# A change to a kernel

A Trainium2 kernel in Tile for eight cores. Each change is traced through the code before it is run; then its result is given, and at the end why.

## The inputs

From the reference program:

~~~python
D_MODEL = 1024
BATCH = 1
SEQ = 256
DEPTH = 1
DEC_BATCH = 1
DEC_SEQ = 2048
PAST_LEN = 128
CONV_WIDTH = D_MODEL // 2
CONV_GROUPS = 8
CONV_TAPS = 3
N_HEADS = 8
QK_NOPE_DIM = 64
QK_ROPE_DIM = 32
V_HEAD_DIM = 64
ATTN_WIDTH = N_HEADS * V_HEAD_DIM
Q_LORA_RANK = 384
KV_LORA_RANK = 256
MIX_WIDTH = CONV_WIDTH + ATTN_WIDTH
ROPE_THETA = 10000.0
Q_BLOCK = 128
NORM_EPS = 1e-6
SPLIT_SIZES = (CONV_WIDTH, CONV_WIDTH, CONV_WIDTH, CONV_WIDTH,
               Q_LORA_RANK, KV_LORA_RANK, QK_ROPE_DIM, ATTN_WIDTH)
IN_WIDTH = 4 * CONV_WIDTH + Q_LORA_RANK + KV_LORA_RANK + QK_ROPE_DIM + ATTN_WIDTH
kernel_name = "hymba_shortconv_mla_sandwich_encoder"
_drawn_inputs = setup_float32
def setup_float32(seed: int = 0) -> dict:
    key = jax.random.key(0)
    ks = jax.random.split(key, 12)
    f32 = jnp.float32
    nrm = lambda k, shp, scale: (jax.random.normal(k, shp, f32) * scale)
    return {
        "x_prompt": nrm(ks[0], (BATCH, SEQ, D_MODEL), 1.0),
        "x_sample": nrm(ks[1], (DEC_BATCH, DEC_SEQ, D_MODEL), 1.0),
        "norm_pre": 1.0 + nrm(ks[2], (DEPTH, D_MODEL), 0.02),
        "w_in": nrm(ks[3], (DEPTH, D_MODEL, IN_WIDTH), D_MODEL ** -0.5),
        "conv_w": nrm(ks[4], (DEPTH, CONV_TAPS, CONV_WIDTH), CONV_TAPS ** -0.5),
        "q_norm": 1.0 + nrm(ks[5], (DEPTH, Q_LORA_RANK), 0.02),
        "w_uq": nrm(ks[6], (DEPTH, Q_LORA_RANK, N_HEADS * (QK_NOPE_DIM + QK_ROPE_DIM)), Q_LORA_RANK ** -0.5),
        "kv_norm": 1.0 + nrm(ks[7], (DEPTH, KV_LORA_RANK), 0.02),
        "w_ukv": nrm(ks[8], (DEPTH, KV_LORA_RANK, N_HEADS * (QK_NOPE_DIM + V_HEAD_DIM)), KV_LORA_RANK ** -0.5),
        "w_out": nrm(ks[9], (DEPTH, MIX_WIDTH, D_MODEL), MIX_WIDTH ** -0.5),
        "norm_post": 1.0 + nrm(ks[10], (DEPTH, D_MODEL), 0.02),
    }
def setup_float32(seed=0):
    import zlib
    import numpy as np
    out = dict(_drawn_inputs(seed))
    spreads = {}
    factors = {'q_norm': 8.0, 'kv_norm': 8.0, 'norm_post': 4.123}
    for name, (base, spread) in spreads.items():
        noise = np.random.default_rng([zlib.crc32(name.encode()), seed]).standard_normal(out[name].shape)
        drawn = base * np.exp(spread * noise) if base else spread * noise
        out[name] = __import__('jax').numpy.asarray(drawn.astype(out[name].dtype))
    for name, factor in factors.items():
        out[name] = (out[name] * factor).astype(out[name].dtype)
    return out
def setup_inputs():
    return {k: jnp.asarray(v).astype(jnp.bfloat16) for k, v in setup_float32(0).items()}
~~~

## The kernel

This version passes the check below.

~~~python
import math
import numpy as np
import concourse.bass as bass
import concourse.tile as tile
from concourse.libnrt import PhysicalAddress, get_dma_mask_from_physical, logical_to_physical_core_id
from concourse import mybir
F32 = mybir.dt.float32
F16 = mybir.dt.float16
BF = mybir.dt.bfloat16
AF = mybir.ActivationFunctionType
ALU = mybir.AluOpType
AX = mybir.AxisListType
ENG = mybir.EngineType
D = 1024
NT = 292
NK = 290
PO = 258
H = 8
EPS = 1e-6
GROUPS = [list(range(8))]
def input_shard_spec():
    return {}
def _tables():
    inv = 1.0 / (10000.0 ** (np.arange(0, 32, 2, dtype=np.float32) / 32.0))
    tab = np.ones((8, 128, 2 * NT + 1), np.float32)
    for r in range(8):
        pos = np.zeros(NT, np.float32)
        pos[1:257] = r * 256 + np.arange(256)
        pos[259:291] = r * 32 + np.arange(32)
        ang = (pos[None, :] * inv[:, None].astype(np.float32)).astype(np.float32)
        c, s = np.cos(ang), np.sin(ang)
        for j in range(4):
            tab[r, 32 * j : 32 * j + 32, 0:NT] = np.concatenate([c, c])
            tab[r, 32 * j : 32 * j + 32, NT : 2 * NT] = np.concatenate([-s, s])
        if r == 0:
            tab[r, 35, 2 * NT] = 0.0
            tab[r, 1, 2 * NT] = 0.0
        if r == 7:
            tab[r, 0, 2 * NT] = 0.0
            tab[r, 34, 2 * NT] = 0.0
    return tab
def kernel(tc: tile.TileContext, ins: dict, outs: list) -> None:
    nc = tc.nc
    tab_d = nc.inline_tensor(_tables(), name="rope_tab")
    with (
        tc.sbuf_pool(name="cst", bufs=1) as cst,
        tc.sbuf_pool(name="wk", bufs=2) as wk,
        tc.psum_pool(name="ps", bufs=1) as ps,
        tc.manual_schedule(engines={ENG.PE, ENG.Activation, ENG.DVE, ENG.Pool, ENG.SP}),
    ):
        _body(tc, nc, ins, outs, tab_d, cst, wk, ps)
def _body(tc, nc, ins, outs, tab_d, cst, wk, ps):
    xs, xp = ins["x_sample"], ins["x_prompt"]
    w_in, w_uq, w_ukv, w_out = ins["w_in"], ins["w_uq"], ins["w_ukv"], ins["w_out"]
    y_p, y_s = outs
    state = {}
    def S():
        return ps.tile([128, 2, 512], F32, name="pS", tag="S", bufs=2)
    def Tt(dt=F32, shape=None):
        return ps.tile(shape or [128, 512], dt, name="pT", tag="T", bufs=2)
    def M(j, dt=F32, shape=None):
        return ps.tile(shape or [128, 512], dt, name=f"pM{j}", tag=f"M{j}")
    x_sb = [cst.tile([128, D], BF, name=f"x{i}") for i in range(3)]
    xpo = cst.tile([32, D], BF, name="xpo")
    rows = cst.tile([25, 128], BF, name="rows")
    tab = cst.tile([128, 2 * NT + 1], F32, name="tab")
    ident = cst.tile([128, 128], F16, name="ident")
    ident_b = cst.tile([128, 128], BF, name="ident_b")
    warm = cst.tile([128, 512], BF, name="warm", tag="cv")
    ones256 = cst.tile([128, 128], BF, name="ones256")
    ones128 = cst.tile([128, 128], BF, name="ones128")
    lnc = cst.tile([128, 1], F32, name="lnc")
    def wtile(n, name):
        return cst.tile([128, 8, n], BF, name=name, tag=name)
    wkv, wql = wtile(288, "wkv"), wtile(384, "wql")
    wza, wzc, wu, wc, wb = (wtile(512, nm) for nm in ("wza", "wzc", "wu", "wc", "wb"))
    wukv = cst.tile([128, 2, 1024], BF, name="wukv", tag="wukv")
    wuq = cst.tile([128, 3, 768], BF, name="wuq", tag="wuq")
    wo = cst.tile([128, 8, D], BF, name="wo")
    gpost = cst.tile([128, D], BF, name="gpost")
    def wload(eng, t, c0, c1):
        eng.dma_start(t[:], w_in[0, :, c0:c1].rearrange("(k p) c -> p k c", p=128))
    nc.vector.memset(warm[:], 0.0)
    nc.scalar.preload_act_table_set("natural_log_exp_and_others")
    nc.gpsimd.dma_start(rows[0:8, :], ins["norm_pre"][0].rearrange("(k p) -> k p", p=128))
    nc.gpsimd.dma_start(rows[8:11, :], ins["q_norm"][0].rearrange("(k p) -> k p", p=128))
    nc.gpsimd.dma_start(rows[11:13, :], ins["kv_norm"][0].rearrange("(k p) -> k p", p=128))
    nc.gpsimd.dma_start(rows[13:25, :], ins["conv_w"][0].rearrange("t (k p) -> (t k) p", p=128))
    pid = nc.partition_id([ENG.SP])
    pid_a = nc.partition_id([ENG.Activation])
    nc.sync.dma_start(x_sb[0][:], xs[0, bass.ds(pid * 256, 128), :])
    nc.scalar.dma_start(x_sb[1][:], xs[0, bass.ds(pid_a * 256 + 128, 128), :])
    nc.sync.dma_start(x_sb[2][2:34, :], xp[0, bass.ds(pid * 32, 32), :])
    wload(nc.scalar, wkv, 2432, 2720)
    nc.sync.dma_start(x_sb[2][0:1, :], xs[0, bass.ds((pid * 256 + 256) % 2048, 1), :])
    nc.sync.dma_start(x_sb[2][35:36, :], xs[0, bass.ds((pid * 256 + 2047) % 2048, 1), :])
    nc.sync.dma_start(x_sb[2][1:2, :], xp[0, bass.ds((pid * 32 + 255) % 256, 1), :])
    nc.sync.dma_start(x_sb[2][34:35, :], xp[0, bass.ds((pid * 32 + 32) % 256, 1), :])
    nc.sync.dma_start(tab[:], tab_d[bass.ds(pid, 1), :, :].rearrange("o p t -> (o p) t"))
    nc.sync.dma_start(wukv[:], w_ukv[0].rearrange("(k p) c -> p k c", p=128))
    wload(nc.sync, wql, 2048, 2432)
    nc.sync.dma_start(wuq[:], w_uq[0].rearrange("(k p) c -> p k c", p=128))
    wload(nc.sync, wza, 2720, 3232)
    wload(nc.sync, wzc, 1536, 2048)
    nc.sync.dma_start(xpo[:], xp[0, bass.ds(pid * 32, 32), :])
    nc.gpsimd.memset(ident[:], 0.0)
    nc.gpsimd.affine_select(
        out=ident[:], in_=ident[:], compare_op=ALU.not_equal, fill=1.0, base=0, pattern=[[-1, 128]], channel_multiplier=1
    )
    nc.vector.tensor_copy(ident_b[:], ident[:])
    nc.vector.memset(ones256[:], 1.0 / 256)
    nc.vector.memset(ones128[:], 1.0 / 128)
    nc.vector.memset(lnc[:], 0.5 * math.log(3.0) - 0.5 * math.log(96.0))
    KT = cst.tile([97, H, NK], F16, name="KT")
    V = cst.tile([128, 2, H, 65], BF, name="V")
    Vp = cst.tile([32, H, 65], BF, name="Vp")
    latkv = cst.tile([128, 2, 388], F16, name="latkv")
    sqkv = cst.tile([128, 2, NT], BF, name="sqkv")
    wkp = cst.tile([128, 8, 128], BF, name="wkp", tag="wkp")
    wk_c = cst.tile([128, 2, 512], BF, name="wk_c")
    wqn = cst.tile([128, 3, 512], BF, name="wqn", tag="wqn")
    wqp = cst.tile([128, 3, 2, 256], BF, name="wqp", tag="wqp")
    nc.vector.memset(latkv[:, :, NT:388], 0.0)
    nc.gpsimd.memset(wkp[:, :, 64:128], 0.0)
    nc.gpsimd.memset(KT[96:97, :, :], 1.0)
    nc.gpsimd.memset(V[:, :, :, 64:65], 1.0)
    nc.gpsimd.memset(Vp[:, :, 64:65], 1.0)
    nc.gpsimd.tensor_copy(wkp[:, :, 0:32], wkv[:, :, 256:288])
    nc.gpsimd.tensor_copy(wkp[:, :, 32:48], wkv[:, :, 272:288])
    nc.gpsimd.tensor_copy(wkp[:, :, 48:64], wkv[:, :, 256:272])
    for k in range(2):
        nc.gpsimd.tensor_copy(
            wk_c[:, k, :].rearrange("p (h d) -> p h d", d=64),
            wukv[:, k, :].rearrange("p (h e) -> p h e", e=128)[:, :, 0:64],
        )
    for k in range(3):
        src = wuq[:, k, :].rearrange("p (h e) -> p h e", e=96)
        pe = wqp[:, k, 0, :].rearrange("p (h e) -> p h e", e=32)
        sw = wqp[:, k, 1, :].rearrange("p (h e) -> p h e", e=32)
        nc.gpsimd.tensor_copy(pe, src[:, :, 64:96])
        nc.gpsimd.tensor_copy(sw[:, :, 0:16], src[:, :, 80:96])
        nc.gpsimd.tensor_copy(sw[:, :, 16:32], src[:, :, 64:80])
    for k in range(3):
        src = wuq[:, k, :].rearrange("p (h e) -> p h e", e=96)
        nc.gpsimd.tensor_copy(wqn[:, k, :].rearrange("p (h d) -> p h d", d=64), src[:, :, 0:64])
    pw = M(1)
    def spin(n):
        for _ in range(n):
            nc.tensor.matmul(pw[:], warm[:, 0:128], warm[:], start=True, stop=True)
    hT = cst.tile([128, 8, NT], F16, name="hT", tag="hT")
    scal = cst.tile([128, 25], F32, name="scal")
    sq_junk = cst.tile([128, D], BF, name="sq_junk")
    sq_junk2 = cst.tile([128, D], BF, name="sq_junk2", tag="gz")
    ss3 = [cst.tile([128, 1], F32, name=f"ssx{i}") for i in range(3)]
    ln3 = [cst.tile([128, 1], F32, name=f"lnx{i}") for i in range(3)]
    rs3 = [cst.tile([128, 1], F32, name=f"rsx{i}") for i in range(3)]
    dg3 = [cst.tile([128, 128], F16, name=f"dg{i}", tag=f"y{i}0") for i in range(3)]
    sizes = (128, 128, 36)
    def x_rstd(i):
        n = sizes[i]
        nc.scalar.activation(ln3[i][:n, :], ss3[i][:n, :], AF.Ln, scale=1.0 / D, bias=EPS)
        nc.scalar.activation(rs3[i][:n, :], ln3[i][:n, :], AF.Exp, scale=-0.5)
    def x_sq(i):
        n = sizes[i]
        nc.scalar.activation(sq_junk[:n, :], x_sb[i][:n, :], AF.Square, accum_out=ss3[i][:n, :])
    def x_diag(i):
        n = sizes[i]
        if i == 2:
            nc.vector.tensor_mul(rs3[i][:n, :], rs3[i][:n, :], tab[:n, 2 * NT : 2 * NT + 1])
        nc.vector.tensor_scalar_mul(dg3[i][:n, :n], ident[:n, :n], rs3[i][:n, 0:1])
    def x_t(i):
        n = sizes[i]
        pt = S()[:].rearrange("p a (b t) -> p (a b) t", t=128)
        for k in range(8):
            nc.tensor.matmul(
                pt[:, k, 0:n], x_sb[i][:n, k * 128 : (k + 1) * 128], dg3[i][:n, :n], start=True, stop=True
            )
        return pt
    def g_mul(dst, src, k0, k1):
        gb = scal[:, k0:k1].unsqueeze(2)
        nc.vector.tensor_tensor(dst, src, gb.to_broadcast(list(dst.shape)), ALU.mult)
    spin(10)
    pr = M(0, BF, [128, 32])
    nc.tensor.transpose(pr[:, 0:25], rows[:, :], ident_b[0:25, 0:25])
    nc.vector.scalar_tensor_tensor(
        sq_junk2[:], x_sb[1][:], 1.0, x_sb[1][:], ALU.mult, ALU.mult, accum_out=ss3[1][:]
    )
    nc.vector.tensor_copy(scal[:], pr[:, 0:25])
    x_sq(0)
    x_rstd(0)
    x_rstd(1)
    x_diag(0)
    pt = x_t(0)
    spin(2)
    x_diag(1)
    g_mul(hT[:, :, 1:129], pt, 0, 8)
    pt = x_t(1)
    spin(3)
    x_sq(2)
    x_rstd(2)
    x_diag(2)
    g_mul(hT[:, 0:4, 129:257], pt[:, 0:4, :], 0, 4)
    for k in range(4, 8):
        nc.scalar.activation(hT[:, k, 129:257], pt[:, k, :], AF.Copy, scale=scal[:, k : k + 1])
    pt = x_t(2)
    g_mul(hT[:, :, 257:292], pt[:, :, 0:35], 0, 8)
    g_mul(hT[:, :, 0:1], pt[:, :, 35:36], 0, 8)
    def proj(out, w, c):
        for k in range(8):
            nc.tensor.matmul(out, w[:, k, c * 128 : (c + 1) * 128], hT[:, k, :], start=(k == 0), stop=(k == 7))
    def proj2(w, jj):
        p = S()
        for e in range(2):
            proj(p[:, e, 0:NT], w, 2 * jj + e)
        return p
    rk = cst.tile([128, NT], F32, name="rk")
    mq = cst.tile([128, NT], F32, name="mq")
    latq = cst.tile([128, 3, NT], F16, name="latq")
    sqq = cst.tile([128, 3, NT], BF, name="sqq")
    kr = cst.tile([32, 2, NT], F32, name="kr")
    kpe = cst.tile([32, NT], F16, name="kpe")
    pkv = S()
    for k in range(2):
        proj(pkv[:, k, 0:NT], wkv, k)
    nc.scalar.activation(sqkv[:], pkv[:, :, 0:NT], AF.Square)
    pkp = M(0)
    proj(pkp[:, 0:NT], wkp, 0)
    nc.vector.tensor_tensor(kr[:, 0, :], pkp[0:32, 0:NT], tab[0:32, 0:NT], ALU.mult)
    nc.vector.tensor_tensor(kr[:, 1, :], pkp[32:64, 0:NT], tab[32:64, NT : 2 * NT], ALU.mult)
    pss = M(1)
    for k in range(2):
        nc.tensor.matmul(pss[:, 0:NT], ones256[:], sqkv[:, k, :], start=(k == 0), stop=(k == 1))
    nc.scalar.activation(rk[:], pss[:, 0:NT], AF.Ln, bias=EPS)
    nc.scalar.activation(rk[:], rk[:], AF.Exp, scale=-0.5)
    pqs = [Tt()[:, 0:NT], Tt()[:, 0:NT]]
    for k in range(2):
        proj(pqs[k], wql, k)
        nc.scalar.activation(sqq[:, k, :], pqs[k], AF.Square)
    for k in range(2):
        nc.vector.scalar_tensor_tensor(
            latkv[:, k, 0:NT], pkv[:, k, 0:NT], scal[:, 11 + k : 12 + k], rk[:], ALU.mult, ALU.mult
        )
    nc.vector.tensor_tensor(kpe[:], kr[:, 0, :], kr[:, 1, :], ALU.add)
    nc.vector.tensor_copy(KT[64:96, :, :], kpe[:, 1 : 1 + NK].unsqueeze(1).to_broadcast([32, H, NK]))
    def k_up(jj):
        pk = S()
        for j2 in range(2):
            j = 2 * jj + j2
            for k in range(2):
                nc.tensor.matmul(
                    pk[:, j2, 0:NT], wk_c[:, k, j * 128 : (j + 1) * 128], latkv[:, k, 0:NT],
                    start=(k == 0), stop=(k == 1),
                )
        nc.vector.tensor_copy(KT[0:64, 4 * jj : 4 * jj + 3 : 2, :], pk[0:64, :, 1 : 1 + NK])
        nc.scalar.activation(KT[0:64, 4 * jj + 1 : 4 * jj + 4 : 2, :], pk[64:128, :, 1 : 1 + NK], AF.Copy)
    def v_up(j, p):
        o = (1, 129, 259)[j]
        for k in range(2):
            nc.tensor.matmul(
                p[:, :], latkv[:, k, o : o + 128],
                wukv[:, k, :].rearrange("p (h e) -> p h e", e=128)[:, :, 64:128],
                start=(k == 0), stop=(k == 1),
            )
    k_up(0)
    k_up(1)
    pqs.append(M(0)[:, 0:NT])
    proj(pqs[2], wql, 2)
    nc.scalar.activation(sqq[:, 2, :], pqs[2], AF.Square)
    pza = S()
    proj(pza[:, 0, 0:NT], wza, 0)
    pssq = M(1)
    for k in range(3):
        nc.tensor.matmul(pssq[:, 0:NT], ones128[:], sqq[:, k, :], start=(k == 0), stop=(k == 2))
    nc.scalar.activation(mq[:], pssq[:, 0:NT], AF.Ln, bias=3 * EPS)
    nc.scalar.activation(mq[:], mq[:], AF.Exp, scale=-0.5, bias=lnc[:, 0:1])
    for k in range(3):
        nc.vector.scalar_tensor_tensor(
            latq[:, k, :], pqs[k], scal[:, 8 + k : 9 + k], mq[:], ALU.mult, ALU.mult
        )
    proj(pza[:, 1, 0:NT], wza, 1)
    gz = cst.tile([128, 4, NT], BF, name="gz", tag="gz")
    gc = cst.tile([128, 4, NT], BF, name="gc")
    nc.scalar.activation(gz[:, 0:2, :], pza[:, :, 0:NT], AF.Silu)
    QT = cst.tile([97, H, NK], F16, name="QT")
    rab = cst.tile([128, 2, 2, NT], F16, name="rab", tag="rab")
    ra, rb = rab[:, 0], rab[:, 1]
    mixT = cst.tile([128, 8, NK], BF, name="mixT")
    cu = cst.tile([128, 4, NT], BF, name="cu", tag="wkp")
    cv = cst.tile([128, 4, NK], BF, name="cv", tag="cv")
    u_sb = cst.tile([128, 4, NT], BF, name="u_sb")
    def q_pe(e, dst, t0):
        p = S()
        for j in range(2):
            for k in range(3):
                nc.tensor.matmul(
                    p[:, j, 0:NT], wqp[:, k, e, j * 128 : j * 128 + 128], latq[:, k, :], start=(k == 0), stop=(k == 2)
                )
        nc.vector.tensor_tensor(
            dst, p[:, :, 0:NT], tab[:, t0 : t0 + NT].unsqueeze(1).to_broadcast([128, 2, NT]), ALU.mult
        )
    def q_nope(jj):
        p = S()
        for j2 in range(2):
            j = 2 * jj + j2
            for k in range(3):
                nc.tensor.matmul(
                    p[:, j2, 0:NT], wqn[:, k, j * 128 : j * 128 + 128], latq[:, k, :], start=(k == 0), stop=(k == 2)
                )
        nc.vector.tensor_copy(QT[0:64, 4 * jj : 4 * jj + 3 : 2, :], p[0:64, :, 1 : 1 + NK])
        nc.scalar.activation(QT[0:64, 4 * jj + 1 : 4 * jj + 4 : 2, :], p[64:128, :, 1 : 1 + NK], AF.Copy)
    def gate(w, dst, jj):
        p = proj2(w, jj)
        nc.scalar.activation(dst[:, 2 * jj : 2 * jj + 2, :], p[:, :, 0:NT], AF.Silu)
    def conv_u(j):
        p = Tt()
        proj(p[:, 0:NT], wu, j)
        nc.scalar.activation(u_sb[:, j, :], p[:, 0:NT], AF.Copy)
    def conv_c(j):
        p = S()
        proj(p[:, 0, 0:NT], wc, j)
        wt = [scal[:, 13 + 4 * t + j : 14 + 4 * t + j] for t in range(3)]
        nc.vector.tensor_tensor(cu[:, j, :], p[:, 0, 0:NT], u_sb[:, j, :], ALU.mult)
        nc.vector.tensor_scalar_mul(cv[:, j, :], cu[:, j, 0:NK], wt[0])
        nc.vector.scalar_tensor_tensor(cv[:, j, :], cu[:, j, 1 : 1 + NK], wt[1], cv[:, j, :], ALU.mult, ALU.add)
        nc.vector.scalar_tensor_tensor(cv[:, j, :], cu[:, j, 2 : 2 + NK], wt[2], cv[:, j, :], ALU.mult, ALU.add)
        nc.gpsimd.tensor_mul(cv[:, j, :], cv[:, j, :], gc[:, j, 1 : 1 + NK])
    def conv_b(j):
        p = S()
        proj(p[:, 0, 0:NT], wb, j)
        nc.vector.tensor_tensor(mixT[:, j, :], p[:, 0, 1 : 1 + NK], cv[:, j, :], ALU.mult)
    gate(wza, gz, 1)
    q_pe(0, ra, 0)
    q_pe(1, rb, NT)
    for h in range(H):
        sl = slice(32 * (h % 4), 32 * (h % 4) + 32)
        nc.vector.tensor_tensor(
            QT[64:96, h, :], ra[sl, h // 4, 1 : 1 + NK], rb[sl, h // 4, 1 : 1 + NK], ALU.add
        )
    pv01 = S()
    v_up(0, pv01[:, 0])
    v_up(1, pv01[:, 1])
    nc.scalar.activation(V[:, :, :, 0:64], pv01[:].rearrange("p b (h d) -> p b h d", d=64), AF.Copy)
    pv2 = S()
    v_up(2, pv2[:, 0])
    nc.vector.tensor_copy(Vp[:, :, 0:64], pv2[0:32, 0, :].rearrange("p (h d) -> p h d", d=64))
    KTa = cst.tile([97, 8, H, NK], F16, name="KTa")
    Va = cst.tile([128, 8, 2, H, 65], BF, name="Va")
    Vpa = cst.tile([128, 2, H, 65], BF, name="Vpa")
    with tc.collective(replica_groups=GROUPS, shared_outs=[KTa[:], Va[:], Vpa[:]], sems=2) as cc:
        n = cc.remote_dma_broadcast_einops(
            KTa[:].rearrange("p r h t -> p r (h t)"), KT[:].rearrange("p h t -> p (h t)"),
            remote_sem=cc.sems[0], repeat="R p f -> S p R f",
        )
        wload(nc.gpsimd, wu, 0, 512)
        m = cc.remote_dma_broadcast_einops(
            Va[:].rearrange("p r b h d -> p r (b h d)"), V[:].rearrange("p b h d -> p (b h d)"),
            remote_sem=cc.sems[1], repeat="R p f -> S p R f",
        )
        m += cc.remote_dma_broadcast_einops(
            Vpa[:].rearrange("p a h d -> p a (h d)"), Vp[:].rearrange("p h d -> p (h d)"),
            remote_sem=cc.sems[1], repeat="R (a p) f -> S (R p) a f", sizes={"a": 2},
        )
        wload(nc.gpsimd, wc, 1024, 1536)
        wload(nc.gpsimd, wb, 512, 1024)
        nc.gpsimd.dma_start(wo[:], w_out[0].rearrange("(k p) c -> p k c", p=128))
        nc.gpsimd.dma_start(gpost[:], ins["norm_post"][0].partition_broadcast(128))
        cc.wait_inc(cc.sems[0], n, acquire=[KTa[:]])
        cc.wait_inc(cc.sems[1], m, acquire=[Va[:], Vpa[:]])
    q_nope(0)
    gate(wzc, gc, 0)
    q_nope(1)
    units = [(b, h) for b in range(2) for h in range(H)]
    att_all = cst.tile([128, 3, 512], BF, name="att_all", tag="wukv")
    att = [att_all[:, 0], att_all[:, 1]]
    att_p = att_all[0:32, 2]
    PTa = cst.tile([128, 2, 16, 128], BF, name="PTa", tag="wza")
    PTb = cst.tile([128, 16, 128], BF, name="PTb", tag="wql")
    PTs = [PTa[:, 0], PTa[:, 1], PTb[:]]
    PT = {}
    om = [M(j) for j in range(2)]
    def s_pass(i, c):
        b, h = units[i]
        if c == 0:
            state[i] = wk.tile([128, 2], F32, name="nm2", bufs=4)
        nm2 = state[i]
        p = S()
        for e in range(2):
            r = 4 * c + 2 * e
            nc.tensor.matmul(
                p[:, e, :], QT[0:96, h, b * 128 : b * 128 + 128], KTa[0:96, r : r + 2, h, 0:256],
                start=True, stop=True,
            )
        nc.vector.tensor_reduce(
            nm2[:, c : c + 1], p[:].rearrange("p a b -> p (a b)"), AX.X, ALU.max, negate=True
        )
        if c == 1:
            nm = wk.tile([128, 1], F16, name="nm", bufs=4)
            nc.vector.tensor_tensor(nm[:], nm2[:, 0:1], nm2[:, 1:2], ALU.min)
            state[i] = nm
    def row(i):
        b, h = units[i]
        pm = om[1 - (max(i - 2, 0) // 4) % 2][:, 384:512]
        nc.tensor.matmul(pm, state[i][:, 0:1].to_broadcast([128, 128]), ident[:], start=True, stop=True)
        nc.scalar.activation(QT[96:97, h, b * 128 : b * 128 + 128], pm[96:97, :], AF.Copy)
    def st_pass(i, c):
        b, h = units[i]
        pt = PTs[i % 3]
        PT[i] = pt
        p = Tt()
        for e in range(4):
            kt = 4 * c + e
            r, hf = kt // 2, kt % 2
            nc.tensor.matmul(
                p[:, e * 128 : e * 128 + 128], KTa[0:97, r, h, hf * 128 : hf * 128 + 128],
                QT[0:97, h, b * 128 : b * 128 + 128], start=True, stop=True,
            )
        nc.scalar.activation(
            pt[:, 4 * c : 4 * c + 4, :], p[:].rearrange("p (k q) -> p k q", q=128), AF.Exp
        )
    def pv(i, half):
        b, h = units[i]
        hh = h % 4
        o, pt = om[(i // 4) % 2][:, 0:260].rearrange("p (h d) -> p h d", d=65), PT[i]
        for kt in range(8 * half, 8 * half + 8):
            nc.tensor.matmul(
                o[:, hh, :], pt[:, kt, :], Va[:, kt // 2, kt % 2, h, :], start=(kt == 0), stop=(kt == 15)
            )
        if hh == 3 and half == 1:
            rc = wk.tile([128, 4], F32, name="rc")
            nc.vector.reciprocal(rc[:], o[:, :, 64])
            nc.vector.tensor_tensor(
                att[b][:, (h - 3) * 64 : (h + 1) * 64].rearrange("p (h d) -> p h d", d=64),
                o[:, :, 0:64], rc[:].unsqueeze(2).to_broadcast([128, 4, 64]), ALU.mult,
            )
    def att_t(b, g):
        pm = ps.tile([128, 2, 128], BF, name="pA", tag="T" if (b, g) == (1, 1) else "S", bufs=2)
        for e in range(2):
            c = 2 * g + e
            nc.tensor.transpose(pm[:, e, :], att[b][:, c * 128 : (c + 1) * 128], ident_b[:])
        nc.vector.tensor_tensor(
            mixT[:, 4 + 2 * g : 6 + 2 * g, b * 128 : b * 128 + 128], pm[:],
            gz[:, 2 * g : 2 * g + 2, 1 + b * 128 : 129 + b * 128], ALU.mult,
        )
    KTp = cst.tile([97, 2, H, 128], F16, name="KTp", tag="wuq")
    for a in range(2):
        nc.gpsimd.tensor_copy(
            KTp[:, a, :, :].rearrange("p h (r t) -> p h r t", t=16),
            KTa[:, :, :, PO + a * 16 : PO + a * 16 + 16].rearrange("p r h t -> p h r t"),
        )
    pst = {}
    def p_s():
        p = S()[:, 0]
        for h in range(H):
            nc.tensor.matmul(
                p[(h % 4) * 32 : (h % 4) * 32 + 32, (h // 4) * 256 : (h // 4) * 256 + 256],
                QT[0:96, h, PO : PO + 32], KTa[0:96, :, h, PO : PO + 32],
                start=True, stop=True, tile_position=(0, (h % 4) * 32), skip_group_check=True,
            )
        nm = cst.tile([128, 2], F16, name="nmp")
        nc.vector.tensor_reduce(nm[:], p.rearrange("p (g k) -> p g k", g=2), AX.X, ALU.max, negate=True)
        pst["nm"] = nm
    def p_row():
        pm = Tt()
        for g in range(2):
            nc.tensor.matmul(
                pm[:, g * 128 : g * 128 + 128], pst["nm"][:, g : g + 1].to_broadcast([128, 128]), ident[:],
                start=True, stop=True,
            )
        nc.scalar.activation(
            QT[96:97, :, PO : PO + 32], pm[96:97, 0:256].rearrange("p (h q) -> p h q", q=32), AF.Copy
        )
    def p_st():
        p = Tt()
        for a in range(2):
            for h in range(H):
                i = a * 8 + h
                nc.tensor.matmul(
                    p[:, i * 32 : i * 32 + 32], KTp[0:97, a, h, :],
                    QT[0:97, h, PO : PO + 32], start=True, stop=True,
                )
        ptp = cst.tile([128, 16, 32], BF, name="ptp")
        nc.scalar.activation(ptp[:], p[:].rearrange("p (k q) -> p k q", q=32), AF.Exp)
        pst["pt"] = ptp
    def p_pv():
        p = S()
        for h in range(H):
            for a in range(2):
                nc.tensor.matmul(
                    p[0:32, h // 4, (h % 4) * 65 : (h % 4) * 65 + 65], pst["pt"][:, a * 8 + h, :],
                    Vpa[:, a, h, :], start=(a == 0), stop=(a == 1),
                )
        rc = cst.tile([32, 2, 4], F32, name="rcp")
        ov = p[0:32, :, 0:260].rearrange("p g (h d) -> p g h d", d=65)
        nc.vector.reciprocal(rc[:], ov[:, :, :, 64])
        for g in range(2):
            nc.vector.tensor_tensor(
                att_p[:, g * 256 : g * 256 + 256].rearrange("p (h d) -> p h d", d=64),
                ov[:, g, :, 0:64], rc[:, g, :].unsqueeze(2).to_broadcast([32, 4, 64]), ALU.mult,
            )
    def p_t():
        pm = ps.tile([128, 4, 32], BF, name="pA", tag="S", bufs=2)
        for c in range(4):
            nc.tensor.transpose(pm[:, c, :], att_p[:, c * 128 : (c + 1) * 128], ident_b[0:32, 0:32])
        nc.vector.tensor_tensor(
            mixT[:, 4:8, PO : PO + 32], pm[:], gz[:, :, PO + 1 : PO + 33], ALU.mult
        )
    Y = [[cst.tile([128, 512], BF, name=f"Y{i}{e}", tag=f"y{i}{e}") for e in range(2)] for i in range(3)]
    Ya = [
        [cst.tile([128, 8, 512], BF, name=f"Ya{i}{e}", tag=(("wu", "wc"), ("wb", "wzc"))[i][e]) for e in range(2)]
        for i in range(2)
    ]
    Ya2 = cst.tile([128, 2, D], BF, name="Ya2", tag="hT")
    po = {}
    yt = [cst.tile([128, D], BF, name=f"yt{i}", tag=("wqn", "wqp", "rab")[i]) for i in range(3)]
    def out_mm(i, e, ks):
        n, o = ((128, 0), (128, 128), (32, PO))[i]
        if i not in po:
            p = S()
            po[i] = [p[:, 0], p[:, 1]]
        for k in ks:
            nc.tensor.matmul(
                po[i][e][:n, :], mixT[:, k, o : o + n], wo[:, k, e * 512 : e * 512 + 512],
                start=(k == 0), stop=(k == 7),
            )
    def out_sq(i, e):
        n = (128, 128, 32)[i]
        if e == 0:
            state["ss", i] = wk.tile([128, 2], F32, name="ss2")
        nc.scalar.activation(
            sq_junk[:n, e * 512 : e * 512 + 512], po[i][e][:n, :], AF.Square, accum_out=state["ss", i][:n, e : e + 1]
        )
    def out_norm(i):
        n = (128, 128, 32)[i]
        ss, p = state["ss", i], po[i]
        s1 = wk.tile([128, 1], F32, name="ss")
        lnv = wk.tile([128, 1], F32, name="lnv")
        rstd = wk.tile([128, 1], F32, name="rstd")
        nc.vector.tensor_tensor(s1[:n, :], ss[:n, 0:1], ss[:n, 1:2], ALU.add)
        nc.scalar.activation(lnv[:n, :], s1[:n, :], AF.Ln, scale=1.0 / D, bias=EPS)
        nc.scalar.activation(rstd[:n, :], lnv[:n, :], AF.Exp, scale=-0.5)
        t = yt[i]
        xin = x_sb[i] if i < 2 else xpo
        for e in range(2):
            es = slice(e * 512, e * 512 + 512)
            nc.vector.scalar_tensor_tensor(t[:n, es], p[e][:n, :], rstd[:n, 0:1], gpost[:n, es], ALU.mult, ALU.mult)
            nc.vector.tensor_tensor(Y[i][e][:n, :], t[:n, es], xin[:n, es], ALU.add)
    n = len(units)
    extra = {}
    for i, f in enumerate(
        [(conv_u, 0), (conv_u, 1), (conv_c, 0), (conv_c, 1), (conv_u, 2), (conv_b, 0), (conv_c, 2), (conv_u, 3),
         (conv_b, 1), (conv_c, 3), (conv_b, 2), (conv_b, 3)]
    ):
        extra[i] = f
    def unit(i):
        late = (0, 1)[i - n + 2] if i >= n - 2 else None
        st_pass(i, 0)
        if i == n - 1:
            out_sq(0, 0)
            out_sq(0, 1)
            out_norm(0)
        if i + 2 < n:
            s_pass(i + 2, 0)
        st_pass(i, 1)
        if i + 1 < n and i % 4 != 1:
            row(i + 1)
        if i >= 1:
            pv(i - 1, 0)
        if late is not None:
            out_mm(late, 0, range(6 if late else 8))
        if i in extra:
            extra[i][0](extra[i][1])
        st_pass(i, 2)
        if i + 1 < n and i % 4 == 1:
            row(i + 1)
        if i + 2 < n:
            s_pass(i + 2, 1)
        if i >= 1:
            pv(i - 1, 1)
        st_pass(i, 3)
        if late is not None:
            out_mm(late, 1, range(6 if late else 8))
        if i in (5, 9, 13):
            att_t(units[i - 2][0], units[i - 2][1] // 4)
        if i == 4:
            p_s()
        if i == 5:
            p_row()
        if i == 6:
            p_st()
        if i == 7:
            p_pv()
        if i == 8:
            p_t()
    s_pass(0, 0)
    s_pass(0, 1)
    gate(wzc, gc, 1)
    nc.scalar.preload_act_table_set("natural_log_exp_and_others")
    s_pass(1, 0)
    s_pass(1, 1)
    row(0)
    for i in range(12):
        unit(i)
    shared = [t[:] for y in Ya for t in y] + [Ya2[:]]
    with tc.collective(replica_groups=GROUPS, shared_outs=shared, sems=5) as cc2:
        for i in range(12, n):
            unit(i)
        pv(n - 1, 0)
        pv(n - 1, 1)
        out_mm(2, 0, range(4))
        att_t(1, 1)
        out_mm(2, 0, (4, 5))
        for e in range(2):
            out_mm(1, e, (6, 7))
            out_sq(1, e)
        out_norm(1)
        out_mm(2, 0, (6, 7))
        out_mm(2, 1, range(8))
        out_sq(2, 0)
        out_sq(2, 1)
        out_norm(2)
        ys = y_s[0].rearrange("(r b p) d -> b p r d", b=2, p=128)
        store = nc.sync.dma_start
        pieces = ((0, 0, 0), (0, 1, 1), (1, 0, 2), (1, 1, 3), (2, 0, 4), (2, 1, 4))
        for arm in tc.SwitchCoreId([ENG.Pool, ENG.SP]):
            rank = arm.logical % 8
            phys = [
                logical_to_physical_core_id(arm.logical - rank + r, arm.node_id_4, trn_type="TRN2") for r in range(8)
            ]
            masks = [get_dma_mask_from_physical(p, phys[0]) for p in phys]
            if rank == 0:
                inc = [0] * 5
                for r in range(1, 8):
                    for _, _, sem in pieces:
                        inc[sem] += bin(masks[r]).count("1")
                cc2.wait_entry_barrier(synchronizes=shared)
                for i, e, sem in pieces:
                    es = slice(e * 512, e * 512 + 512)
                    if i < 2:
                        store(ys[i, :, 0, es], Y[i][e][:])
                        cc2.wait_inc(cc2.sems[sem], inc[sem], acquire=[Ya[i][e][:]])
                        store(ys[i, :, 1:8, es], Ya[i][e][:, 0:7, :])
                    else:
                        store(y_p[0, 0:32, es], Y[2][e][:32, :])
                        if e == 1:
                            cc2.wait_inc(cc2.sems[sem], inc[sem], acquire=[Ya2[:]])
                            store(y_p[0, 32:128, :], Ya2[32:128, 0, :])
                            store(y_p[0, 128:256, :], Ya2[:, 1, :])
            else:
                pa = PhysicalAddress.from_phys(phys[0], node_id=arm.node_id_4)
                for i, e, sem in pieces:
                    if i < 2:
                        dst, src = Ya[i][e][:, rank - 1, :], Y[i][e][:]
                    else:
                        q = 32 * (rank % 4)
                        dst, src = Ya2[q : q + 32, rank // 4, e * 512 : e * 512 + 512], Y[2][e][:32, :]
                    cc2.remote_dma(
                        dst, src, remote_sem=cc2.sems[sem], pid=pa.pnc, routing_id=pa.rid, dma_engine_mask=masks[rank]
                    )
~~~

## The check

Each version is built for the chip and then run in the instruction-level simulator with its race detector on. The run must end, and the outputs must be finite and agree with the reference within bounds. A version can fail by a data race, a semaphore race, a deadlock, NaN or inf, wrong values, a read of memory that it has not written, or a refusal by the build. The simulator fills memory that was never written with NaN and refuses most reads of bytes that still belong to an earlier tile. Tile gives a tile its slot at its first write; tiles of one tag take their slots in the order in which the code first writes them, while other ready work may be reordered; a deadlock over slots is found when the kernel is built.

## Change 1, to the kernel above

~~~diff
--- before.py
+++ after.py
@@ -42,14 +42,15 @@
 def kernel(tc: tile.TileContext, ins: dict, outs: list) -> None:
     nc = tc.nc
     tab_d = nc.inline_tensor(_tables(), name="rope_tab")
+    fold_d = nc.inline_tensor(np.tile(np.eye(32, dtype=np.float32), (4, 4)), name="fold32")
     with (
         tc.sbuf_pool(name="cst", bufs=1) as cst,
         tc.sbuf_pool(name="wk", bufs=2) as wk,
         tc.psum_pool(name="ps", bufs=1) as ps,
         tc.manual_schedule(engines={ENG.PE, ENG.Activation, ENG.DVE, ENG.Pool, ENG.SP}),
     ):
-        _body(tc, nc, ins, outs, tab_d, cst, wk, ps)
-def _body(tc, nc, ins, outs, tab_d, cst, wk, ps):
+        _body(tc, nc, ins, outs, tab_d, fold_d, cst, wk, ps)
+def _body(tc, nc, ins, outs, tab_d, fold_d, cst, wk, ps):
     xs, xp = ins["x_sample"], ins["x_prompt"]
     w_in, w_uq, w_ukv, w_out = ins["w_in"], ins["w_uq"], ins["w_ukv"], ins["w_out"]
     y_p, y_s = outs
@@ -61,7 +62,9 @@
     def M(j, dt=F32, shape=None):
         return ps.tile(shape or [128, 512], dt, name=f"pM{j}", tag=f"M{j}")
     x_sb = [cst.tile([128, D], BF, name=f"x{i}") for i in range(3)]
-    xpo = cst.tile([32, D], BF, name="xpo")
+    xpo = cst.tile([128, 256], BF, name="xpo")
+    gpo = cst.tile([128, 256], BF, name="gpo")
+    fold = cst.tile([128, 128], F32, name="fold")
     rows = cst.tile([25, 128], BF, name="rows")
     tab = cst.tile([128, 2 * NT + 1], F32, name="tab")
     ident = cst.tile([128, 128], F16, name="ident")
@@ -102,7 +105,11 @@
     nc.sync.dma_start(wuq[:], w_uq[0].rearrange("(k p) c -> p k c", p=128))
     wload(nc.sync, wza, 2720, 3232)
     wload(nc.sync, wzc, 1536, 2048)
-    nc.sync.dma_start(xpo[:], xp[0, bass.ds(pid * 32, 32), :])
+    nc.sync.dma_start(fold[:], fold_d[:, :])
+    for j in range(4):
+        js = slice(256 * j, 256 * j + 256)
+        nc.sync.dma_start(xpo[32 * j : 32 * j + 32, :], xp[0, bass.ds(pid * 32, 32), js])
+        nc.sync.dma_start(gpo[32 * j : 32 * j + 32, :], ins["norm_post"][0][js].partition_broadcast(32))
     nc.gpsimd.memset(ident[:], 0.0)
     nc.gpsimd.affine_select(
         out=ident[:], in_=ident[:], compare_op=ALU.not_equal, fill=1.0, base=0, pattern=[[-1, 128]], channel_multiplier=1
@@ -251,8 +258,10 @@
                     pk[:, j2, 0:NT], wk_c[:, k, j * 128 : (j + 1) * 128], latkv[:, k, 0:NT],
                     start=(k == 0), stop=(k == 1),
                 )
-        nc.vector.tensor_copy(KT[0:64, 4 * jj : 4 * jj + 3 : 2, :], pk[0:64, :, 1 : 1 + NK])
-        nc.scalar.activation(KT[0:64, 4 * jj + 1 : 4 * jj + 4 : 2, :], pk[64:128, :, 1 : 1 + NK], AF.Copy)
+        for e in range(2):
+            sl = slice(64 * e, 64 * e + 64)
+            nc.vector.tensor_copy(KT[0:64, 4 * jj + e, :], pk[sl, 0, 1 : 1 + NK])
+            nc.scalar.activation(KT[0:64, 4 * jj + 2 + e, :], pk[sl, 1, 1 : 1 + NK], AF.Copy)
     def v_up(j, p):
         o = (1, 129, 259)[j]
         for k in range(2):
@@ -285,6 +294,7 @@
     rab = cst.tile([128, 2, 2, NT], F16, name="rab", tag="rab")
     ra, rb = rab[:, 0], rab[:, 1]
     mixT = cst.tile([128, 8, NK], BF, name="mixT")
+    tap = cst.tile([128, 3, NK], F32, name="tap", tag="wqp")
     cu = cst.tile([128, 4, NT], BF, name="cu", tag="wkp")
     cv = cst.tile([128, 4, NK], BF, name="cv", tag="cv")
     u_sb = cst.tile([128, 4, NT], BF, name="u_sb")
@@ -306,8 +316,10 @@
                 nc.tensor.matmul(
                     p[:, j2, 0:NT], wqn[:, k, j * 128 : j * 128 + 128], latq[:, k, :], start=(k == 0), stop=(k == 2)
                 )
-        nc.vector.tensor_copy(QT[0:64, 4 * jj : 4 * jj + 3 : 2, :], p[0:64, :, 1 : 1 + NK])
-        nc.scalar.activation(QT[0:64, 4 * jj + 1 : 4 * jj + 4 : 2, :], p[64:128, :, 1 : 1 + NK], AF.Copy)
+        for e in range(2):
+            sl = slice(64 * e, 64 * e + 64)
+            nc.vector.tensor_copy(QT[0:64, 4 * jj + e, :], p[sl, 0, 1 : 1 + NK])
+            nc.scalar.activation(QT[0:64, 4 * jj + 2 + e, :], p[sl, 1, 1 : 1 + NK], AF.Copy)
     def gate(w, dst, jj):
         p = proj2(w, jj)
         nc.scalar.activation(dst[:, 2 * jj : 2 * jj + 2, :], p[:, :, 0:NT], AF.Silu)
@@ -320,10 +332,11 @@
         proj(p[:, 0, 0:NT], wc, j)
         wt = [scal[:, 13 + 4 * t + j : 14 + 4 * t + j] for t in range(3)]
         nc.vector.tensor_tensor(cu[:, j, :], p[:, 0, 0:NT], u_sb[:, j, :], ALU.mult)
-        nc.vector.tensor_scalar_mul(cv[:, j, :], cu[:, j, 0:NK], wt[0])
-        nc.vector.scalar_tensor_tensor(cv[:, j, :], cu[:, j, 1 : 1 + NK], wt[1], cv[:, j, :], ALU.mult, ALU.add)
-        nc.vector.scalar_tensor_tensor(cv[:, j, :], cu[:, j, 2 : 2 + NK], wt[2], cv[:, j, :], ALU.mult, ALU.add)
-        nc.gpsimd.tensor_mul(cv[:, j, :], cv[:, j, :], gc[:, j, 1 : 1 + NK])
+        for t in range(3):
+            nc.gpsimd.tensor_scalar_mul(tap[:, t, :], cu[:, j, t : t + NK], wt[t])
+        nc.gpsimd.tensor_add(tap[:, 0, :], tap[:, 0, :], tap[:, 1, :])
+        nc.gpsimd.tensor_add(tap[:, 0, :], tap[:, 0, :], tap[:, 2, :])
+        nc.gpsimd.tensor_mul(cv[:, j, :], tap[:, 0, :], gc[:, j, 1 : 1 + NK])
     def conv_b(j):
         p = S()
         proj(p[:, 0, 0:NT], wb, j)
@@ -333,16 +346,16 @@
     q_pe(1, rb, NT)
     for h in range(H):
         sl = slice(32 * (h % 4), 32 * (h % 4) + 32)
-        nc.vector.tensor_tensor(
+        (nc.vector if h < 4 else nc.gpsimd).tensor_tensor(
             QT[64:96, h, :], ra[sl, h // 4, 1 : 1 + NK], rb[sl, h // 4, 1 : 1 + NK], ALU.add
         )
-    pv01 = S()
-    v_up(0, pv01[:, 0])
-    v_up(1, pv01[:, 1])
-    nc.scalar.activation(V[:, :, :, 0:64], pv01[:].rearrange("p b (h d) -> p b h d", d=64), AF.Copy)
-    pv2 = S()
-    v_up(2, pv2[:, 0])
-    nc.vector.tensor_copy(Vp[:, :, 0:64], pv2[0:32, 0, :].rearrange("p (h d) -> p h d", d=64))
+    pv0, pv1, pv2 = M(0), M(1), Tt()
+    v_up(0, pv0)
+    v_up(1, pv1)
+    v_up(2, pv2)
+    nc.scalar.activation(V[:, 0, :, 0:64], pv0[:, :].rearrange("p (h d) -> p h d", d=64), AF.Copy)
+    nc.scalar.activation(V[:, 1, :, 0:64], pv1[:, :].rearrange("p (h d) -> p h d", d=64), AF.Copy)
+    nc.vector.tensor_copy(Vp[:, :, 0:64], pv2[0:32, :].rearrange("p (h d) -> p h d", d=64))
     KTa = cst.tile([97, 8, H, NK], F16, name="KTa")
     Va = cst.tile([128, 8, 2, H, 65], BF, name="Va")
     Vpa = cst.tile([128, 2, H, 65], BF, name="Vpa")
@@ -368,6 +381,8 @@
         cc.wait_inc(cc.sems[1], m, acquire=[Va[:], Vpa[:]])
     q_nope(0)
     gate(wzc, gc, 0)
+    gate(wzc, gc, 1)
+    nc.scalar.preload_act_table_set("natural_log_exp_and_others")
     q_nope(1)
     units = [(b, h) for b in range(2) for h in range(H)]
     att_all = cst.tile([128, 3, 512], BF, name="att_all", tag="wukv")
@@ -504,60 +519,74 @@
         nc.vector.tensor_tensor(
             mixT[:, 4:8, PO : PO + 32], pm[:], gz[:, :, PO + 1 : PO + 33], ALU.mult
         )
-    Y = [[cst.tile([128, 512], BF, name=f"Y{i}{e}", tag=f"y{i}{e}") for e in range(2)] for i in range(3)]
+    Y = [[cst.tile([128, 512], BF, name=f"Y{i}{e}", tag=f"y{i}{e}") for e in range(2)] for i in range(2)]
+    Y2 = cst.tile([128, 256], BF, name="Y2", tag="y20")
     Ya = [
         [cst.tile([128, 8, 512], BF, name=f"Ya{i}{e}", tag=(("wu", "wc"), ("wb", "wzc"))[i][e]) for e in range(2)]
         for i in range(2)
     ]
-    Ya2 = cst.tile([128, 2, D], BF, name="Ya2", tag="hT")
+    Ya2 = cst.tile([128, 7, 256], BF, name="Ya2", tag="wkv")
     po = {}
     yt = [cst.tile([128, D], BF, name=f"yt{i}", tag=("wqn", "wqp", "rab")[i]) for i in range(3)]
     def out_mm(i, e, ks):
-        n, o = ((128, 0), (128, 128), (32, PO))[i]
         if i not in po:
             p = S()
             po[i] = [p[:, 0], p[:, 1]]
         for k in ks:
             nc.tensor.matmul(
-                po[i][e][:n, :], mixT[:, k, o : o + n], wo[:, k, e * 512 : e * 512 + 512],
+                po[i][e], mixT[:, k, i * 128 : i * 128 + 128], wo[:, k, e * 512 : e * 512 + 512],
                 start=(k == 0), stop=(k == 7),
             )
-    def out_sq(i, e):
-        n = (128, 128, 32)[i]
-        if e == 0:
-            state["ss", i] = wk.tile([128, 2], F32, name="ss2")
-        nc.scalar.activation(
-            sq_junk[:n, e * 512 : e * 512 + 512], po[i][e][:n, :], AF.Square, accum_out=state["ss", i][:n, e : e + 1]
-        )
-    def out_norm(i):
-        n = (128, 128, 32)[i]
-        ss, p = state["ss", i], po[i]
-        s1 = wk.tile([128, 1], F32, name="ss")
+    def out_norm(i, w):
+        p = po[i]
+        ss = [wk.tile([128, 1], F32, name=f"sso{e}") for e in range(2)]
+        bias = wk.tile([128, 1], F32, name="bias")
         lnv = wk.tile([128, 1], F32, name="lnv")
         rstd = wk.tile([128, 1], F32, name="rstd")
-        nc.vector.tensor_tensor(s1[:n, :], ss[:n, 0:1], ss[:n, 1:2], ALU.add)
-        nc.scalar.activation(lnv[:n, :], s1[:n, :], AF.Ln, scale=1.0 / D, bias=EPS)
-        nc.scalar.activation(rstd[:n, :], lnv[:n, :], AF.Exp, scale=-0.5)
+        for e in range(2):
+            nc.scalar.activation(sq_junk[:, e * 512 : e * 512 + 512], p[e], AF.Square, accum_out=ss[e][:])
+        nc.vector.tensor_scalar(bias[:], ss[0][:], 1.0 / D, EPS, ALU.mult, ALU.add)
+        nc.scalar.activation(lnv[:], ss[1][:], AF.Ln, scale=1.0 / D, bias=bias[:, 0:1])
+        nc.scalar.activation(rstd[:], lnv[:], AF.Exp, scale=-0.5)
         t = yt[i]
-        xin = x_sb[i] if i < 2 else xpo
-        for e in range(2):
-            es = slice(e * 512, e * 512 + 512)
-            nc.vector.scalar_tensor_tensor(t[:n, es], p[e][:n, :], rstd[:n, 0:1], gpost[:n, es], ALU.mult, ALU.mult)
-            nc.vector.tensor_tensor(Y[i][e][:n, :], t[:n, es], xin[:n, es], ALU.add)
+        for c in range(0, D, w):
+            cs, e, es = slice(c, c + w), c // 512, slice(c % 512, c % 512 + w)
+            nc.vector.scalar_tensor_tensor(t[:, cs], p[e][:, es], rstd[:, 0:1], gpost[:, cs], ALU.mult, ALU.mult)
+            nc.vector.tensor_tensor(Y[i][e][:, es], t[:, cs], x_sb[i][:, cs], ALU.add)
+    def p_out():
+        p = S()[:, 0, 0:256]
+        for k in range(8):
+            for j in range(4):
+                nc.tensor.matmul(
+                    p[32 * j : 32 * j + 32, :], mixT[:, k, PO : PO + 32], wo[:, k, 256 * j : 256 * j + 256],
+                    start=(k == 0), stop=(k == 7), tile_position=(0, 32 * j), skip_group_check=True,
+                )
+        ss = wk.tile([128, 1], F32, name="sso0")
+        nc.scalar.activation(sq_junk[:, 0:256], p, AF.Square, accum_out=ss[:])
+        pst["po"], pst["ss"] = p, ss
+    def p_norm():
+        pf = Tt()
+        nc.tensor.matmul(pf[:, 0:1], fold[:], pst["ss"][:], start=True, stop=True)
+        lnv = wk.tile([128, 1], F32, name="lnv")
+        rstd = wk.tile([128, 1], F32, name="rstd")
+        nc.scalar.activation(lnv[:], pf[:, 0:1], AF.Ln, scale=1.0 / D, bias=EPS)
+        nc.scalar.activation(rstd[:], lnv[:], AF.Exp, scale=-0.5)
+        t = yt[2][:, 0:256]
+        nc.vector.scalar_tensor_tensor(t, pst["po"], rstd[:, 0:1], gpo[:], ALU.mult, ALU.mult)
+        nc.vector.tensor_tensor(Y2[:], t, xpo[:], ALU.add)
     n = len(units)
     extra = {}
     for i, f in enumerate(
-        [(conv_u, 0), (conv_u, 1), (conv_c, 0), (conv_c, 1), (conv_u, 2), (conv_b, 0), (conv_c, 2), (conv_u, 3),
-         (conv_b, 1), (conv_c, 3), (conv_b, 2), (conv_b, 3)]
+        [(conv_u, 2), (conv_c, 0), (conv_u, 3), (conv_c, 1), (conv_b, 0), (conv_c, 2), (conv_b, 1), (conv_c, 3),
+         (conv_b, 2), None, (conv_b, 3)]
     ):
-        extra[i] = f
+        if f:
+            extra[i] = f
     def unit(i):
         late = (0, 1)[i - n + 2] if i >= n - 2 else None
         st_pass(i, 0)
         if i == n - 1:
-            out_sq(0, 0)
-            out_sq(0, 1)
-            out_norm(0)
+            out_norm(0, 512)
         if i + 2 < n:
             s_pass(i + 2, 0)
         st_pass(i, 1)
@@ -591,36 +620,32 @@
             p_pv()
         if i == 8:
             p_t()
+        if i == 9:
+            p_out()
+        if i == 10:
+            p_norm()
     s_pass(0, 0)
     s_pass(0, 1)
-    gate(wzc, gc, 1)
-    nc.scalar.preload_act_table_set("natural_log_exp_and_others")
+    conv_u(0)
     s_pass(1, 0)
+    conv_u(1)
     s_pass(1, 1)
     row(0)
     for i in range(12):
         unit(i)
     shared = [t[:] for y in Ya for t in y] + [Ya2[:]]
-    with tc.collective(replica_groups=GROUPS, shared_outs=shared, sems=5) as cc2:
+    with tc.collective(replica_groups=GROUPS, shared_outs=shared, sems=7) as cc2:
         for i in range(12, n):
             unit(i)
         pv(n - 1, 0)
         pv(n - 1, 1)
-        out_mm(2, 0, range(4))
         att_t(1, 1)
-        out_mm(2, 0, (4, 5))
         for e in range(2):
             out_mm(1, e, (6, 7))
-            out_sq(1, e)
-        out_norm(1)
-        out_mm(2, 0, (6, 7))
-        out_mm(2, 1, range(8))
-        out_sq(2, 0)
-        out_sq(2, 1)
-        out_norm(2)
+        out_norm(1, 256)
         ys = y_s[0].rearrange("(r b p) d -> b p r d", b=2, p=128)
         store = nc.sync.dma_start
-        pieces = ((0, 0, 0), (0, 1, 1), (1, 0, 2), (1, 1, 3), (2, 0, 4), (2, 1, 4))
+        pieces = [(2, 0, 256, 0), (0, 0, 512, 1), (0, 512, 512, 2)] + [(1, 256 * q, 256, 3 + q) for q in range(4)]
         for arm in tc.SwitchCoreId([ENG.Pool, ENG.SP]):
             rank = arm.logical % 8
             phys = [
@@ -628,31 +653,29 @@
             ]
             masks = [get_dma_mask_from_physical(p, phys[0]) for p in phys]
             if rank == 0:
-                inc = [0] * 5
-                for r in range(1, 8):
-                    for _, _, sem in pieces:
-                        inc[sem] += bin(masks[r]).count("1")
+                inc = sum(bin(m).count("1") for m in masks[1:])
                 cc2.wait_entry_barrier(synchronizes=shared)
-                for i, e, sem in pieces:
-                    es = slice(e * 512, e * 512 + 512)
+                for i, c, w, sem in pieces:
+                    es = slice(c % 512, c % 512 + w)
                     if i < 2:
-                        store(ys[i, :, 0, es], Y[i][e][:])
-                        cc2.wait_inc(cc2.sems[sem], inc[sem], acquire=[Ya[i][e][:]])
-                        store(ys[i, :, 1:8, es], Ya[i][e][:, 0:7, :])
+                        store(ys[i, :, 0, c : c + w], Y[i][c // 512][:, es])
+                        dst = Ya[i][c // 512][:, 0:7, es]
+                        cc2.wait_inc(cc2.sems[sem], inc, acquire=[dst])
+                        store(ys[i, :, 1:8, c : c + w], dst)
                     else:
-                        store(y_p[0, 0:32, es], Y[2][e][:32, :])
-                        if e == 1:
-                            cc2.wait_inc(cc2.sems[sem], inc[sem], acquire=[Ya2[:]])
-                            store(y_p[0, 32:128, :], Ya2[32:128, 0, :])
-                            store(y_p[0, 128:256, :], Ya2[:, 1, :])
+                        cc2.wait_inc(cc2.sems[sem], inc, acquire=[Ya2[:]])
+                        for j in range(4):
+                            js, ps_ = slice(256 * j, 256 * j + 256), slice(32 * j, 32 * j + 32)
+                            store(y_p[0, 0:32, js], Y2[ps_, :])
+                            store(y_p[0, 32:256, js].rearrange("(r t) c -> t r c", t=32), Ya2[ps_, :, :])
             else:
                 pa = PhysicalAddress.from_phys(phys[0], node_id=arm.node_id_4)
-                for i, e, sem in pieces:
+                for i, c, w, sem in pieces:
+                    es = slice(c % 512, c % 512 + w)
                     if i < 2:
-                        dst, src = Ya[i][e][:, rank - 1, :], Y[i][e][:]
+                        dst, src = Ya[i][c // 512][:, rank - 1, es], Y[i][c // 512][:, es]
                     else:
-                        q = 32 * (rank % 4)
-                        dst, src = Ya2[q : q + 32, rank // 4, e * 512 : e * 512 + 512], Y[2][e][:32, :]
+                        dst, src = Ya2[:, rank - 1, :], Y2[:]
                     cc2.remote_dma(
                         dst, src, remote_sem=cc2.sems[sem], pid=pa.pnc, routing_id=pa.rid, dma_engine_mask=masks[rank]
                     )
~~~

### Trace

1. The diff, hunk by hunk.
 - `kernel`/`_body`: a DRAM constant `fold_d`, 128x128 fp32.
 - `xpo` becomes [128,256]; new `gpo` [128,256] and `fold` [128,128].
 - Nine loads on SP fill `fold`, `xpo` and `gpo`.
 - `k_up`, `q_nope`: the PSUM copies are split by half and by bank of the S tile.
 - `tap` [128,3,290] fp32, tag `wqp`.
 - `conv_c`: the taps move to Pool.
 - The `QT[64:96]` adds for h >= 4 move to Pool.
 - `pv0, pv1, pv2` take tags M0, M1, T in place of S.
 - `gate(wzc, gc, 1)` and the table preload move before `q_nope(1)`.
 - `Y2` takes tag `y20`; `Ya2` [128,7,256] takes tag `wkv`.
 - `out_norm` is rewritten; `p_out` and `p_norm` are new; `out_mm(2, ...)` and `out_sq` go.
 - `extra` is reordered; `unit` calls `p_out` at 9 and `p_norm` at 10; `conv_u(0)` and `conv_u(1)` run before the units.
 - The second collective has 7 semaphores and seven pieces.

2. Loads. Do they fill every byte read later? For j = 0..3, `xpo[32*j : 32*j+32, :]` and `gpo[32*j : 32*j+32, :]` cover partitions 0..127 with 256 columns each, and `fold[:]` is loaded whole. `np.tile(np.eye(32), (4, 4))` is 128x128, so each output partition sums the four partitions with the same index mod 32. All are filled before `p_norm`.

3. `k_up` and `q_nope`. Is the head map right? For jj = 0, bank 0 holds j = 0 (heads 0 and 1) and bank 1 holds j = 1 (heads 2 and 3). The vector copies write heads `4*jj+e` = 0, 1 from bank 0; the scalar copies write `4*jj+2+e` = 2, 3 from bank 1. For jj = 1 they give 4, 5 and 6, 7. The Trainium skill (PSUM) makes two engines on one bank and quadrant collide; here DVE and ACT sit in separate banks. Closed.

4. V projection. `pv0` follows `pqs[2]` on M0, whose last reader is the `latq` product; `pv1` follows `pssq` on M1, read by the `mq` activation. `om` takes M0 and M1 only after the V activations have read them. Each is one 2 KiB bank, and `pv2[0:32, :]` has the 512 columns of `Vp`. The tile dependencies order these.

5. Pool operands. Could Pool touch PSUM, which it cannot reach? In `conv_c` the PSUM product stays on `nc.vector.tensor_tensor(cu[:, j, :], p[:, 0, 0:NT], ...)`. Pool reads `cu`, `scal`, `tap`, `gc` and writes `tap`, `cv`, all SBUF. The Pool adds read `ra`, `rb` and write `QT`, also SBUF. As for their output starting at partition 64 while inputs start at 0, 32, 64 or 96, the Trainium skill does not say that this is refused.

6. `tap` slot. `wqp` is 3*2*256*2 = 3072 bytes, `tap` 3*290*4 = 3480. First writes on the tag run `wqp`, `tap` (`conv_c(0)`, unit 1), `yt[1]` (`out_norm(1)`). `wqp` is last read in `q_pe`, and `tap` in `conv_c(3)` at unit 7. No cycle arises.

7. S slots. `p_out` holds one S slot from unit 9 until `p_norm` in unit 10. Meanwhile `s_pass(12, 0)`, `conv_b(3)` and `s_pass(12, 1)` need S. Could they wait for the held slot? The other slot is freed after each, by a DVE read emitted before the next user, so a free slot can serve them in turn. The printed lines force no wait on the held one.

8. `p_out` in PSUM. For each k, four matmuls write partitions 0, 32, 64, 96 onward with `tile_position=(0, 32*j)`. Each quadrant has its own group: the k = 0 start clears one bank on one quadrant, so the four groups do not clear each other. 256 fp32 columns are 1024 bytes, inside a bank.

9. `p_out` operands. It reads `mixT[:, k, PO : PO + 32]` for k = 0..7. Who writes each before unit 9 ends? k = 4..7 come from `p_t`, `mixT[:, 4:8, PO : PO + 32]`, called at i == 8. k = 0..3 come only from `conv_b(j)`, which writes `mixT[:, j, :]`, 290 columns including 258..289.

10. The list by index: 0 `conv_u,2`; 1 `conv_c,0`; 2 `conv_u,3`; 3 `conv_c,1`; 4 `conv_b,0`; 5 `conv_c,2`; 6 `conv_b,1`; 7 `conv_c,3`; 8 `conv_b,2`; 9 `None`; 10 `conv_b,3`. So `mixT[:, 0]` is written in unit 4, `mixT[:, 1]` in unit 6, `mixT[:, 2]` in unit 8, and `mixT[:, 3]` in unit 10.

11. `if i == 9: p_out()` stands at the end of `unit(9)`. Its k = 3 matmuls are traced before `conv_b(3)` in `unit(10)`. Could a dependency still put the write first? The dependency of a later write on an earlier read is write-after-read, so it holds `conv_b(3)` back until `p_out` has read. The schedule is manual with PE listed, and `conv_b(3)` also begins with PE matmuls after those of `p_out`.

12. Could anything else have filled `mixT[:, 3, 258:290]`? `mixT` has its own name as tag, with one slot. `att_t` writes only rows 4..7, columns 0..255. No memset touches it. The bytes are unwritten at the read, on every core. In the version before, the prompt rows went through `out_mm(2, ...)` after unit 15, when all four `conv_b` had run.

13. What follows from it: the four matmuls of k = 3 take the NaN fill as stationary operand, the sums in `pst["po"]` become NaN, and Square, `fold`, `rstd` and `Y2` carry it to `y_p`. The read itself comes first.

14. Remaining places, briefly. `out_mm(0, ...)` starts at unit 14, after `conv_b(3)`. In `out_norm`, `bias` = ss0/D + EPS and Ln adds ss1/D, which is the old sum. `Ya2` is 7*256*2 = 3584 bytes on a `wkv` tag of 4608, long out of use. Seven pieces use semaphores 0..6, each with one increment sum over ranks 1..7, so no two pieces share a count. For y_p, row `32*r+t` with r = rank-1 over rows 32..255 matches `Ya2[ps_, r, :]`.

15. Weighing. The slot hold of step 7 is at most a possibility, and the Pool partition shift of step 5 has no rule against it. The read in steps 9 to 12 is certain on every schedule and every core. The forecast is a read of never-written `mixT[:, 3, 258:290]` by `p_out`, met in unit 9; NaN in the prompt output would be its consequence.

Verdict before the run: it reads memory that it has not written, or goes out of bounds (chance of passing: 3 in 100).

### Result

The version read memory that it had not written, or went out of bounds.

~~~text
concourse.bass_interp.WorkerFailure: Worker process crashed during simulation: 1 (exit code 1), 2 (exit code 1), 3 (exit code 1), 4 (exit code 1), 5 (exit code 1), 6 (exit code 1), 7 (exit code 1), 8 (exit code 1)
Worker 1 raised RuntimeError: Attempt to read data for sbuf tensor mixT_410 (id: 66) accessed memory that's uninitialized
(The other workers' errors are in this exception's `raised`, and on stderr.)
~~~

## Trying a fix

Steps 9 to 12 found this: the message's uninitialized `mixT_410` is `mixT[:, 3, 258:290]`, read by `p_out` in unit 9 while `conv_b(3)` waits at list index 10. The write must precede the read; index 9 is free and `cv[:, 3, :]` comes from unit 7.

~~~diff
--- before.py
+++ after.py
@@ -579,5 +579,5 @@
     for i, f in enumerate(
         [(conv_u, 2), (conv_c, 0), (conv_u, 3), (conv_c, 1), (conv_b, 0), (conv_c, 2), (conv_b, 1), (conv_c, 3),
-         (conv_b, 2), None, (conv_b, 3)]
+         (conv_b, 2), (conv_b, 3)]
     ):
         if f:
~~~

Unit 9 now emits `conv_b(3)` before its closing `p_out`, so all eight rows of `mixT` are written for the prompt columns. Unit 9 gains an S tile before `p_out`, while unit 10 loses the one that had to pass beside the held slot. `conv_c(3)` still precedes it by two units. The fp32 fold matmul, the seven pieces and the output layout are untested behind the first fault, yet their arithmetic agrees. Chance of passing: 85 in 100.

The patched version passed the check.

The run confirms that the read has its writer once `conv_b(3)` is called in unit 9; the patched version was not run on a chip. The patch cures the fault and keeps the early `p_out`. It gives up the empty index 9, so one unit less lies between the Pool taps of `conv_c(3)` and `conv_b(3)`. Calling `p_out` at the end of unit 10 and `p_norm` in unit 11 would, by the order of the code, also put the write before the read; that was not run. No run tested the other hunks alone.

## Why change 1 failed

In straight code and among one core's own instructions, a read depends only on writes that stand before it in the code; a write that follows is held back until the read is done, and cannot feed it. That this read stands before its write is seen in the code's order; that bytes of `mixT` were unwritten is what the message reports, and the rows and columns follow from the code. Before the change, the prompt rows were projected after unit 15, behind every `conv_b`. A chip would be harmed too, by the code: leftover SBUF bytes would make the prompt rows wrong.

The trace in hindsight. The forecast was right, and steps 9 to 12 decided it. Step 7 lists three users of tag S beside the held slot; the patch takes away only `conv_b(3)`, and `s_pass(12, 0)` and `s_pass(12, 1)` still pass beside it. A deadlock over slots is found when the kernel is built, and the failing version reached the simulator, so the hold from unit 9 to unit 10 caused none; the patched version keeps that hold and passes. The Pool partition shift of step 5 is settled for the check by the patched version, which keeps it.

To carry over. When a consumer is moved earlier, or its producers are moved or reordered, list the writer of each part that it reads and check that the call of that writer stands before the read in the code.
